# A change to a kernel

A Trainium2 kernel in raw Bass. Each change is traced through the code before it is run; then its result is given, and at the end why.

## The inputs

From the reference program:

~~~python
D_MODEL = 1024
BATCH = 1
SEQ = 1024
DEPTH = 1
DEC_BATCH = 8
DEC_SEQ = 1
PAST_LEN = 1024
PAGE_SIZE = 128
ATTN_HEADS = 16
ATTN_KV_HEADS = 4
HEAD_DIM = 64
ATTN_GROUP = ATTN_HEADS // ATTN_KV_HEADS
WINDOW = 128
ATTN_BLOCK = WINDOW
REL_BUCKETS = 32
REL_MAX_DIST = 128
RWKV_HEAD = 64
RWKV_HEADS = D_MODEL // RWKV_HEAD
RWKV_DIM = RWKV_HEADS * RWKV_HEAD
LORA_W = 64
LORA_A = 64
LORA_G = 128
RWKV_IN = 3 * RWKV_DIM + LORA_W + LORA_A + LORA_G
Q_DIM = ATTN_HEADS * HEAD_DIM
KV_DIM = ATTN_KV_HEADS * HEAD_DIM
IN_TOTAL = Q_DIM + 2 * KV_DIM + RWKV_IN + 2 * D_MODEL
PEER_HEADS = 8
N_KEYS = 128
N_EXPERTS = N_KEYS * N_KEYS
PEER_TOPK = 16
PEER_KEY_DIM = 128
PEER_HALF = PEER_KEY_DIM // 2
PEER_BLOCK = 128
LN_EPS = 1e-5
GN_EPS = 64e-5
DEEPNORM_ALPHA = (2.0 * DEPTH) ** 0.25
DEEPNORM_BETA = (8.0 * DEPTH) ** -0.25
kernel_name = "hybrid_swa_rwkv7_peer_step"
~~~

The reference program's inputs, by name, type and shape:

~~~text
x_prompt: float32 [1, 1024, 1024]
x_sample: float32 [8, 1, 1024]
cache_win_k: float32 [1, 8, 128, 4, 64]
cache_win_v: float32 [1, 8, 128, 4, 64]
state_wkv: float32 [1, 8, 16, 64, 64]
state_shift: float32 [1, 8, 3328]
rel_bias: float32 [32, 16]
w_in: float32 [1, 1024, 6912]
attn_sinks: float32 [1, 16]
w_branch_attn: float32 [1, 1024, 1024]
w_branch_rwkv: float32 [1, 1024, 1024]
w_out: float32 [1, 1024, 1024]
rwkv_mu: float32 [1, 3328]
rwkv_w0: float32 [1, 1024]
rwkv_w_up: float32 [1, 64, 1024]
rwkv_a0: float32 [1, 1024]
rwkv_a_up: float32 [1, 64, 1024]
rwkv_g_up: float32 [1, 128, 1024]
rwkv_k_k: float32 [1, 1024]
rwkv_k_a: float32 [1, 1024]
rwkv_r_k: float32 [1, 1024]
rwkv_lnx_g: float32 [1, 1024]
rwkv_lnx_b: float32 [1, 1024]
ln1_g: float32 [1, 1024]
ln1_b: float32 [1, 1024]
peer_q: float32 [1, 1024, 1024]
peer_keys: float32 [1, 8, 2, 128, 64]
peer_u: float32 [1, 16384, 1024]
peer_v: float32 [1, 16384, 1024]
ln2_g: float32 [1, 1024]
ln2_b: float32 [1, 1024]
~~~

## The kernel

This version passes the check below. Parts that the changes do not touch are left out, as marked.

~~~python
import math
from contextlib import ExitStack, contextmanager
import numpy as np
import concourse.bass as bass
from concourse import mybir
F32 = mybir.dt.float32
U32 = mybir.dt.uint32
ALU = mybir.AluOpType
ACT = mybir.ActivationFunctionType
AX_X = mybir.AxisListType.X
P = 128
DM = 1024
KT = DM // P
NP = 1024
# ... lines 15 to 20 left out
WIN = 128
NB = NP // WIN
NPAIR = NH // 2
# ... lines 24 to 30 left out
T_Q, T_K, T_V, T_XWA, T_XG, T_GA, T_GB, T_PAIR = 0, 8, 10, 12, 13, 14, 22, 30
N_PLAIN = T_PAIR
# ... lines 33 to 38 left out
PH, NKEY, TOPK = 8, 128, 16
SLOTS = PH * TOPK
CAND = [(i, TOPK // (i + 1)) for i in range(TOPK)]
NCAND = sum(n for _, n in CAND)
# ... lines 43 to 46 left out
NFIRST = sum((a1 - a0) * (b1 - b0) for a0, a1, b0, b1 in RUNS_FIRST)
PLACE = [sum(n for _, n in CAND[:a]) + b for a, b in BY_RANK]
assert sorted(PLACE) == list(range(NCAND)) and all((a + 1) * (b + 1) > FIRST8 for a, b in BY_RANK[NFIRST:])
LOW = -3.0e38
EARLY = [0, 1]
FETCHED_1 = [0, 1]
# ... lines 53 to 59 stand in the diff
TGW = 32
NTG = P // TGW
# ... lines 62 to 66 left out
assert NCH * PER_CHUNK < 1 << 24 and STREWN == DENSE[:1]
class Steps:
    def __init__(self, *names):
        self.at = {n: i + 1 for i, n in enumerate(names)}
        self.n = len(names)
        assert len(self.at) == self.n
    def after(self, name, turn=0):
        return turn * self.n + self.at[name]
class Part:
    def __init__(self, tag, t0, n, dec):
        self.tag, self.t0, self.n, self.dec = tag, t0, n, dec
        self.N = n + (NS if dec else 0)
        self.NB, self.NC, self.b0 = n // WIN, n // CL, t0 // WIN
        self.first, self.last = t0 == 0, t0 + n == NP
        self.spans = [(slice(0, n), slice(t0, t0 + n))] + ([(slice(n, self.N), slice(NP, NT))] if dec else [])
        self.ng = 1 if self.N <= 512 else 2
        self.gn = self.N // self.ng
        self.gz = self.gn if self.first else self.gn + 1
        self.z0 = 1 if self.first else 0
        self.x0 = 0 if self.first else t0 - 1
        self.xw = self.ng * self.gz
        self.zw = self.z0 + self.xw
        assert self.gn * self.ng == self.N and self.zw >= 1 + self.N
    def grouped(self, ap):
        return ap.rearrange("p (a b) -> p a b", a=self.ng)
PARTS = [Part("e_", 0, WIN * len(EARLY), True), Part("l_", WIN * len(EARLY), NP - WIN * len(EARLY), False)]
@contextmanager
def signals(nc, tag=""):
    made = []
    def sem(name):
        made.append(nc.alloc_semaphore(tag + name))
        return made[-1]
    yield sem
    nc.clear_and_free_semaphores(made)
# ... lines 101 to 103 left out
class Chooser:
    def __init__(self, nc, T, link, rows=P, heads=PH):
        self.V, self.dve, self.T, self.link, self.n = nc.vector, None, T, link, 0
        self.rows, self.heads, self.at_once = rows, heads, min(2, heads)
# ... lines 108 to 118 left out
    def row(self, n):
        c, x = n // self.heads, n % self.heads
        T = self.T
# ... lines 122 to 141 left out
    def best(self, x):
        T = self.T
        self.best16(T["cand"][:, x, :], T["c2"][:, :], T["fv"][:, x, :], T["fi"][:, x, :])
    def expert_of(self, x):
        V, T, H = self.V, self.T, self.at_once
# ... lines 147 to 191 left out
    def act(self, act, n):
        pass
# ... lines 194 to 199 left out
class Rows:
    def __init__(self, nc, A, sb, sem, blocks, later, h_also, RING, HB, LAG_W, LAG_V, first=None, begun=0):
        self.nc, self.A = nc, A
        self.blocks, self.later, self.hs = blocks, later, blocks + h_also
        self.RING, self.HB, self.LAG_W, self.LAG_V = RING, HB, LAG_W, LAG_V
        self.first, self.c0 = first, 0 if first is None else 1
        self.begun, self.b0 = begun, 1 if begun else 0
        self.NG = SLOTS // 4
        self.NGT = len(blocks) * self.NG
        self.TOTAL = self.NGT + LAG_V + 2
        self.T = A["tiles"]
        self.ring = sb("w_ring", [P, RING, DM])
        self.ln = sb("w_ln", [P, 2, DM])
        self.h = [sb(f"w_h{j}", [P, DM]) for j in range(HB)]
        self.yacc = [sb(f"w_yacc{j}", [P, DM]) for j in range(2)]
        self.dots, self.wts = sb("w_dots", [P, SLOTS]), sb("w_wts", [P, SLOTS])
        self.st, self.ag, self.rs = sb("w_st", [P, 2, 6]), sb("w_ag", [P, 2]), sb("w_rs", [P, 1])
        names = "ln_in used gelu_done var std y_done h_free sc_in scs_read fv_done fe_done idx_done link".split()
        self.S = {n: sem("w_" + n) for n in names}
        self.h_in, self.y_out = ([sem(f"w_{n}{j}") for j in range(2)] for n in ("h_in", "y_out"))
        self.got = [sem(f"w_got{r}") for r in range(RING)]
        self.ch = Chooser(nc, self.T, self.S["link"])
        self.sp_at = self.pool_at = self.act_at = self.dve_at = 0
# ... lines 223 to 227 left out
    def landed(self, q):
        return 16 * (q // self.RING + 1)
# ... lines 230 to 243 left out
    def begin(self, sp, done=0):
# ... lines 245 to 267 left out
    def pool(self, pool, n):
        for g in range(self.pool_at, min(self.pool_at + n, self.NGT + self.LAG_V)):
            if g % self.NG == 0 and g < self.NGT and g // self.NG + self.c0:
                pool.wait_ge(self.S["idx_done"], g // self.NG + self.c0)
# ... lines 272 to 286 left out
    def act(self, act, n):
        S, dots = self.S, self.dots
        for g in range(self.act_at, min(self.act_at + n, self.TOTAL)):
            x = g - 1
            if 0 <= x < self.NGT:
                o = slice(4 * (x % self.NG), 4 * (x % self.NG) + 4)
                act.wait_ge(S["used"], self.u_at(4 * x + 3) + 1)
                act.activation(dots[:, o], dots[:, o], ACT.Gelu).then_inc(S["gelu_done"], 1)
            b, x = g // self.NG, g % self.NG
            if x == self.LAG_V and b:
                act.wait_ge(S["var"], b)
                act.activation(self.rs[:, :], self.rs[:, :], ACT.Sqrt).then_inc(S["std"], 1)
            if x == 28 and b < len(self.blocks) and self.later[b] is not None:
                self.soften(act, b + self.c0, self.later[b])
        self.act_at += n
# ... lines 302 to 327 left out
    def dot(self, dve, n):
        b, q, s, V, ring = n // SLOTS, self.u_at(n), n % SLOTS, self.nc.vector, self.ring
        if s == 0:
            dve.wait_ge(self.h_in[b % self.HB], 16 * (b // self.HB + 1))
        dve.wait_ge(self.got[q % self.RING], self.landed(q))
# ... lines 333 to 339 left out
    def add(self, dve, n):
# ... lines 341 to 346 left out
        dve.wait_ge(self.got[q % self.RING], self.landed(q))
# ... lines 348 to 364 left out
        S, V = self.S, self.nc.vector
# ... lines 366 to 375 left out
        S, V = self.S, self.nc.vector
# ... lines 377 to 390 left out
def load_keys(sp, A, pt, held, kv_in):
    lo, at = (0, WIN) if pt.first else (pt.t0 - WIN, 0)
    for name, t in (("kT", T_K), ("vT", T_V)):
        sp.dma_start(held[name][:, :, at:], A["zT"][t:t + 2, :, lo:pt.t0 + pt.n].rearrange("t p c -> p t c")).then_inc(kv_in, 16)
# ... lines 395 to 400 stand in the diff
    NBUF = 2
    STEPS_ = pt.NB * UNITS
    SLOTS_ = STEPS_ + 2
    NBL, final, n = pt.NB, pt.last, pt.n
# ... lines 405 to 410 stand in the diff
    assert 0 <= more <= SLOTS_
    mid_of, end_of, o = [], [], 0
# ... lines 413 to 417 left out
    assert o == len(left)
# ... lines 419 to 436 left out
    with ExitStack() as ctx:
        xT, ident = A["sb_xT"], A["sb_ident"]
        sb = lambda x, s: ctx.enter_context(nc.sbuf_tensor(pt.tag + x, s, F32))
        psum = lambda x, s: ctx.enter_context(nc.psum_tensor(pt.tag + x, s, F32))
        x0 = pt.t0 - pt.x0
# ... lines 442 to 451 left out
        on = [sb(f"a_on{j}", [P, UN * HD]) for j in range(2)]
# ... lines 453 to 458 left out
        sem = ctx.enter_context(signals(nc, pt.tag))
        tab_in, ones_done, tab_psum, tab_done, tab_out = (sem("p_" + x) for x in ("tab_in", "ones_done", "tab_psum", "tab_done", "tab_out"))
        const_in, x_in, z_psum, z_sbuf = sem("p_const_in"), sem("p_x_in"), sem("p_z_psum"), sem("p_z_sbuf")
        two = lambda x: [sem(f"{x}{j}") for j in range(2)]
        w_in, z_out, q_in, at_out = [sem(f"p_w_in{j}") for j in range(3)], two("p_z_out"), two("a_q_in"), two("a_at_out")
# ... lines 464 to 466 left out
        PER_Z = 16 * len(pt.spans)
        zdec, znat = (sb("p_zdec", [P, NS, N_PLAIN]), sb("p_znat", [P, 2, P])) if pt.dec else (None, None)
        HALF = NS // 2
        assert HALF * N_PLAIN <= P
        zn_out, turned_pe, turned_act = sem("p_zn_out"), sem("p_turned_pe"), sem("p_turned_act")
        N_PRE = (2 if pt.first else 0) + 1
        V0 = 1 if pt.first else 0
        N_V = NBL + 1 - V0
        turned = [(vT, (b + V0) * WIN, t) for b in range(N_V) for t in range(2)] + [(kT, n, t) for t in range(2 if final else 0)]
        WPS = UN * 2 * WIN
# ... lines 477 to 483 stand in the diff
        block = ctx.enter_context(nc.Block())
# ... lines 485 to 502 stand in the diff
                for d, s in ((relb[0:REL_ROWS - 1, :], A["rel_bias"]), (oneh[:, :], A["onehot"])):
# ... lines 504 to 506 left out
                load_bias(sp, A, held, att_in)
# ... lines 508 to 518 stand in the diff
                    sp.wait_ge(tab_out, 16)
# ... lines 520 to 526 stand in the diff
                elif u < N_PLAIN:
                    share = slot_groups * (u + 1 - U0) // (N_PLAIN - U0)
                    bg.sp(sp, share - rows_of)
                    rows_of = share
                    while blocks < NBL and (u - U0 - 1) * NG >= (blocks - 1) * UNITS * len(left) // SLOTS_:
# ... lines 532 to 534 left out
            assert blocks == NBL
            if pt.first:
                sp.wait_ge(const_in, 48)
            if final:
                sp.wait_ge(pre_act, N_PRE_ACT)
                sp.dma_start(A["win_k_p"], knat[:, :]).then_inc(win_out, 16)
# ... lines 541 to 553 stand in the diff
                    mm = pe.matmul(zp[v % 2][:, 0:GN], w[u % 3][:, k, :], xT[:, k, x0 + g * GN:x0 + (g + 1) * GN],
                                   start=(k == 0), stop=(k == KT - 1))
# ... lines 556 to 562 stand in the diff
                    pe.wait_ge(tab_in, 32)
                    pe.wait_ge(ones_done, 1)
                    pe.matmul(tabp, relb[:, :], oneh[:, :], start=True, stop=True).then_inc(tab_psum, 1)
            if pt.first:
# ... lines 567 to 572 left out
            for s in range(SLOTS_):
# ... lines 574 to 598 left out
                if 0 <= m < STEPS_:
                    j, u = m // UNITS, m % UNITS
                    pe.wait_ge(act_done, AC.after(f"cp{m}"))
                    if m >= 1:
                        pe.wait_ge(dve_done, DV.after(f"on{m - 1}"))
# ... lines 604 to 611 left out
                if m >= 0:
                    pe.wait_ge(dve_done, DV.after(f"on{m}"))
                    if m >= 1:
                        pe.wait_ge(act_done, AC.after(f"ac{m - 1}"))
                    for x in range(2):
                        mm = pe.transpose(atp[:, 0, x, :], on[m % 2][:, x * P:(x + 1) * P], ident[:, :])
                    mm.then_inc(pe_done, 1)
# ... lines 619 to 625 stand in the diff
                mm.then_inc(turned_pe, 1)
# ... lines 627 to 636 stand in the diff
                if g < NG - 1:
                    return
# ... lines 639 to 648 stand in the diff
                    act.wait_ge(tab_psum, 1)
                    act.activation(tab[:, :], tabp, ACT.Copy).then_inc(tab_done, 1)
            act.wait_ge(pre_pe, 1)
            for j in range(2):
                w_ = min(WPS, len(turned) * P - j * WPS)
                wv = min(w_, 2 * N_V * P - j * WPS)
                if wv > 0:
                    a = V0 * NKV * HD + j * WPS
                    act.activation(vnat[:, :, :].rearrange("p a b -> p (a b)")[:, a:a + wv], flat[j][:, 0:wv], ACT.Copy).then_inc(pre_act, 1)
                if final and w_ > wv:
                    act.activation(knat[:, :], flat[j][:, wv:w_], ACT.Copy).then_inc(pre_act, 1)
            for s in range(SLOTS_):
                m = s - 1
                if 0 <= m < STEPS_:
# ... lines 663 to 665 left out
                    act.activation(PTs[m % 2][:, :, :, :], ptp[:, :, :, :], ACT.Copy).then_inc(act_done, 1)
# ... lines 667 to 675 left out
                if m >= 0:
# ... lines 677 to 680 left out
                    act.activation(aTs[m % 2][:, :, :], atp[:, 0, :, :], ACT.Copy).then_inc(act_done, 1)
                    act.wait_ge(act_done, AC.after(f"ac{m}"))
                    there = slice(pt.t0 + j * WIN, pt.t0 + (j + 1) * WIN)
                    act.dma_start(A["aT"][2 * u:2 * u + 2, :, there].rearrange("t p c -> p t c"), aTs[m % 2][:, :, :]).then_inc(at_out[m % 2], 16)
                for u, g in end_of[s]:
                    evacuate(u, g)
                if sum(halves[:s + 1]) // 2 > sum(halves[:s]) // 2:
                    bg.act(act, 1)
            if pt.dec:
                act.wait_ge(turned_pe, 1)
                act.activation(znat[0:HALF * N_PLAIN, :, :].rearrange("p a b -> p (a b)"), flat[0][0:HALF * N_PLAIN, 0:2 * P], ACT.Copy).then_inc(turned_act, 1)
                act.wait_ge(turned_act, 1)
                for b in range(NS):
# ... lines 694 to 700 stand in the diff
            if pt.first:
                pool.wait_ge(tab_done, 1)
                pool.dma_start(A["tab"], tab[:, :].unsqueeze(1).broadcast_to([NH, P, 3 * WIN])).then_inc(tab_out, 16)
                pool.wait_ge(tab_out, 16)
            bg.pool(pool, pre_groups + slot_groups)
        @block.vector
        def _(dve):
            V = nc.vector
            if pt.first:
# ... lines 710 to 750 left out
def project_pairs(nc, A, pt, bg, plan):
# ... lines 752 to 760 left out
    n, N, NG, GN, GZ, ZW, z0, NC = pt.n, pt.N, pt.ng, pt.gn, pt.gz, pt.zw, pt.z0, pt.NC
    NSP = len(pt.spans)
# ... lines 763 to 765 left out
    with ExitStack() as ctx:
        xT, ident, bd = A["sb_xT"], A["sb_ident"], A["sb_bd"]
        sb = lambda n, s: ctx.enter_context(nc.sbuf_tensor(pt.tag + n, s, F32))
        sem = ctx.enter_context(signals(nc, pt.tag))
# ... lines 770 to 799 left out
        w_in = [sem(f"q_w_in{j}") for j in range(3)]
# ... lines 801 to 817 left out
        def _(sp):
            for j, t in ((0, T_XWA), (1, T_XG)):
                sp.dma_start(z[j][:, z0:1 + n], A["zT"][t, :, pt.x0:pt.t0 + n]).then_inc(lora_in, 16)
                if dec:
                    sp.dma_start(z[j][:, 1 + n:1 + N], A["zT"][t, :, NP:]).then_inc(lora_in, 16)
            for d, s in ((prm[:, :, :], A["prm"]), (sh[:, :, :], A["shT"]), (mul_[:, :], A["mu_lora"])):
                sp.dma_start(d, s).then_inc(const_in, 16)
            def load(q, p):
                sp.dma_start(w[q][:, :, :], A["w_tiles"][T_PAIR + 3 * p + q]).then_inc(w_in[q], 16)
            def load_up(p):
                sp.dma_start(up[:, :, :], A["up"][p]).then_inc(up_in, 16)
            def store(p):
                sp.wait_ge(act_done, AC.after("g", p))
                for here, there in pt.spans:
                    sp.dma_start(A["gate"][p, :, there], gate[:, here]).then_inc(g_out, 16)
                for name, i in (("alpha", R_ALPHA), ("beta", R_BETA), ("kappa", R_KAPPA), ("rho", R_RHO),
# ... lines 834 to 836 left out
                    if name == "rho":
                        sp.wait_ge(dve_done, DV.after("dend", p))
                        sp.dma_start(A["dend"][p, :, pt.t0 // CL:pt.t0 // CL + NC], dend[:, :]).then_inc(d_out, 16)
# ... lines 840 to 842 left out
                for here, there in pt.spans:
                    sp.dma_start(A["bonus"][p, :, there], bonus[:, here]).then_inc(b_out, 16)
# ... lines 845 to 862 left out
        def _(pe):
# ... lines 864 to 892 left out
            for p in range(NPAIR):
# ... lines 894 to 901 left out
                if p:
                    pe.wait_ge(w_in[1], 16 * p)
                pe.wait_ge(act_done, AC.after("a", p))
                project(Q_PAIR_R, 0, pe_done, lambda: squares(p))
                pe.wait_ge(w_in[2], 16 * p + 16)
# ... lines 907 to 915 left out
                if p + 1 < NPAIR:
                    pe.wait_ge(w_in[0], 16 * p + 16)
# ... lines 918 to 928 left out
        def _(act):
            act.wait_ge(pre_dve, N_LORA)
            act.activation(lora[0][0:HD, :], z[0][0:HD, 1:1 + N], ACT.Tanh).then_inc(pre_act, 1)
            act.activation(lora[1][:, :], z[1][:, 1:1 + N], ACT.Tanh, scale=0.5).then_inc(pre_act, 1)
            act.wait_ge(pre_dve, N_PRE)
            def shift(q, p):
                at = {Q_PAIR_R: 0, Q_PAIR_K: 1, Q_PAIR_V: 2}[q] * NPAIR + p
                act.activation(final[:, at:at + 1], z[q][:, n:n + 1], ACT.Copy).then_inc(final_done, 1)
            def own(q, f, p, mu):
                return act.activation(f[:, :], z[q][:, 1:1 + N], ACT.Copy, scale=rest[:, p, mu:mu + 1])
            def k_evac(p):
                act.wait_ge(k_psum, p + 1)
                act.activation(of_z(0), zp[0][:, :, 0:GZ], ACT.Copy).then_inc(k_sbuf, 1)
# ... lines 942 to 948 left out
            for p in range(NPAIR):
# ... lines 950 to 958 left out
                act.activation(pt.grouped(gate[:, :]), zp[1][:, :, 0:GN], ACT.Copy).then_inc(act_done, 1)
                act.wait_ge(pe_done, PE.after("r", p))
                act.activation(of_z(1), zp[0][:, :, 0:GZ], ACT.Copy).then_inc(act_done, 1)
# ... lines 962 to 980 left out
                act.activation(of_z(2), zp[0][:, :, 0:GZ], ACT.Copy).then_inc(act_done, 1)
# ... lines 982 to 988 left out
                if dec:
# ... lines 990 to 992 left out
                    act.activation(rawn[:, :], tp[0][0:NS, 0:3 * P], ACT.Copy).then_inc(act_done, 1)
# ... lines 994 to 996 left out
            if pt.last:
                act.wait_ge(final_psum, 1)
                act.activation(finaln[:, :], sums[0:NLAST, P:2 * P], ACT.Copy).then_inc(final_sbuf, 1)
# ... lines 1000 to 1104 left out
def scan_pairs(nc, A, pt, bg, plan, side):
# ... lines 1106 to 1140 left out
    with ExitStack() as ctx:
        ident, bd, STc = A["sb_ident"], A["sb_bd"], A["sb_STc"]
        sb = lambda n, s: ctx.enter_context(nc.sbuf_tensor(pt.tag + n, s, F32))
        two = lambda n, s: [sb(f"{n}{j}", s) for j in range(2)]
        psum = lambda n, w: ctx.enter_context(nc.psum_tensor(pt.tag + n, [P, w], F32))
        sem = ctx.enter_context(signals(nc, pt.tag))
# ... lines 1147 to 1150 left out
        gate, bonus = (A["tiles"]["scs"][:, i, 0:n] for i in range(2))
# ... lines 1152 to 1160 left out
        ysb, sqy = [y0, y1], A["tiles"]["eq"][:, 0:HT]
# ... lines 1162 to 1188 left out
        def _(sp):
# ... lines 1190 to 1194 left out
            def load_late(p):
                sp.dma_start(rw[p % 2][:, R_RHO, :], A["rw"][p, R_RHO, :, tokens]).then_inc(rho_in[p % 2], 16)
                sp.dma_start(dend[p % 2][:, :], A["dend"][p, :, pt.t0 // CL:pt.t0 // CL + NC]).then_inc(rho_in[p % 2], 16)
# ... lines 1198 to 1205 left out
            def load_merge(p):
                first = A["sb_first"]
                for x, name in enumerate(("wba_tiles", "wbr_tiles")):
                    sp.dma_start(first["w"][x], A[name][0]).then_inc(merge_in, 16)
# ... lines 1210 to 1250 left out
        def _(pe):
# ... lines 1252 to 1311 left out
            def turn(p, j, more):
# ... lines 1313 to 1361 left out
        def _(act):
# ... lines 1363 to 1380 left out
            def turn(p, j, more):
# ... lines 1382 to 1395 left out
                if final:
# ... lines 1397 to 1399 left out
                    act.activation(fin[:, :], ups[:, 0:HD], ACT.Copy).then_inc(act_chain, 1)
# ... lines 1401 to 1413 left out
        def _(dve):
# ... lines 1415 to 1454 left out
            def turn(p, j, more):
# ... lines 1456 to 1497 left out
def merge(nc, A, pt, bg, plan, side):
    N, NG, GN, NSP = pt.N, pt.ng, pt.gn, len(pt.spans)
    with ExitStack() as ctx:
        sb = lambda x, s: ctx.enter_context(nc.sbuf_tensor(pt.tag + x, s, F32))
        sem = ctx.enter_context(signals(nc, pt.tag))
        bT = A["sb_bT"]
        src = [A["sb_aT"], bT]
        first = A["sb_first"]
# ... lines 1506 to 1511 left out
        w_in, product, opened, gated = each("w_in"), each("product"), each("opened"), each("gated")
# ... lines 1513 to 1520 left out
        def _(sp):
            def store(i):
                sp.wait_ge(summed[i % 2], i // 2 + 1)
                for here, there in pt.spans:
                    sp.dma_start(A["mT"][i, :, there], m[i % 2][:, here]).then_inc(m_out[i % 2], 16)
            for i in range(KT):
                j, r = i % 2, i // 2
                for x, name in enumerate(("wba_tiles", "wbr_tiles")):
                    if r:
                        sp.wait_ge(product[j][x], r)
                    if i:
                        sp.dma_start(w[j][x][:, :, :], A[name][i]).then_inc(w_in[j][x], 16)
                if r:
                    sp.wait_ge(summed[j], r)
                for x, t in enumerate((T_GA, T_GB) if i else ()):
                    for here, there in pt.spans:
                        sp.dma_start(g[j][x][:, here], A["zT"][i + t, :, there]).then_inc(g_in[j], 16)
# ... lines 1538 to 1553 left out
        def _(pe):
            side.turned(pe, by_pair)
            for i in range(KT):
                j, r = i % 2, i // 2
                for x in range(2):
                    if i:
                        pe.wait_ge(w_in[j][x], 16 * (r + j))
# ... lines 1561 to 1615 left out
class NoDecode:
    def banks(self, psum):
# ... lines 1618 to 1624 left out
    def pe(self, pe, p, c):
        pass
    def act(self, act, p):
        pass
# ... lines 1629 to 1636 left out
    def beside(self, pe):
# ... lines 1638 to 1642 left out
class Decode:
    R_, W_, K_, V_, KK_, KKA_ = range(6)
    BH, J = NS * NH, WIN + 1
    def __init__(self, nc, A, pt, ctx, sem):
        self.nc, self.A, self.pt, self.ident = nc, A, pt, A["sb_ident"]
        sb = lambda n, s: ctx.enter_context(nc.sbuf_tensor("d_" + n, s, F32))
        BH, J = self.BH, self.J
        self.DV = Steps("ones", "sink8", "sT0", "sT1", "qk", "self", "s_own", "s_raw", "s", "mx", "ms", "nm", "sd", "den", "rec", "p", "ov",
                        "mu", "mun", "yc", "y2", "var", "tv", "ri", "yn", "b0", "b1", "b2", "b3")
        self.PL = Steps("t0", "h32", "h16", "h8", "h4", "h2", "h1", "Sw", "t1", "S1", "t2", "S2", "t3", "y32", "y16", "y8", "y4", "y2", "y1")
        self.PE = Steps("bias", "sc", "tp", "pT", "o", "yT")
        self.AC = Steps("p", "es", "pT", "oT", "std", "aT")
        self.relb, self.oneh = sb("relb", [REL_ROWS, BH]), sb("oneh", [REL_ROWS, 3 * WIN])
        self.sinks, self.sink8 = sb("sinks", [P, 1]), sb("sink8", [P, 1])
        self.qT, self.oT = sb("qT", [P, KT, NS]), sb("oT", [P, KT, NS])
        self.kc, self.vc, self.S = sb("kc", [P, NS, 2, WIN]), sb("vc", [P, NS, NKV * HD]), sb("S", [P, HD, HD])
        self.qn, self.kn, self.vn = sb("qn", [P, HD]), sb("kn", [P, HD]), sb("vn", [P, HD])
        self.sT, self.s, self.pT = sb("sT", [P, BH]), sb("s", [P, J]), sb("pT", [P, BH])
        small = sb("small", [P, 16])
        self.small = small
        self.mx, self.ms, self.nm, self.sd, self.es, self.sums, self.den, self.own, self.mu, self.var = (small[:, i:i + 1] for i in range(10))
        self.vec, self.tmp = sb("vec", [P, 6, HD]), sb("tmp", [P, HD, HD])
        self.sa, self.y, self.y2 = sb("sa", [P, HD]), sb("y", [P, HD]), sb("y2", [P, HD])
        self.yrow = sb("yrow", [NS, DM])
        self.prm = sb("prm", [P, NPAIR, NPRM])
        self.gate, self.bonus = sb("gate", [P, NPAIR, NS]), sb("bonus", [P, NPAIR, NS])
        names = "att_in own_in rwkv_in y_out y_in caches_out kc_in vc_in S_in prm_in pe_done act_done dve_done pool_done".split()
        self.Q = {n: sem("d_" + n) for n in names}
        self.N_OWN = 5 * NS
    def banks(self, psum):
# ... lines 1673 to 1680 left out
        A, Q = self.A, self.Q
# ... lines 1682 to 1684 left out
        A, Q, zn = self.A, self.Q, self.A["zn"]
# ... lines 1686 to 1702 left out
        A, Q, zn, G, PL = self.A, self.Q, self.A["zn"], self.nc.gpsimd, self.PL
        S, tmp, vec, sa = self.S, self.tmp, self.vec, self.sa
# ... lines 1705 to 1717 left out
        do("t0", G.tensor_tensor(tmp[:, :, :], S[:, :, :], over_v(self.KK_), ALU.mult))
# ... lines 1719 to 1735 left out
    def pe(self, pe, p, c):
        Q, DV, AC, ident = self.Q, self.DV, self.AC, self.ident
        done, halves = Q["pe_done"], [slice(h * HD, (h + 1) * HD) for h in range(2)]
        if (p, c) == (1, 1):
            pe.wait_ge(Q["att_in"], 16 * 4)
            pe.matmul(self.bp, self.relb[:, :], self.oneh[:, WIN - 1:2 * WIN], start=True, stop=True).then_inc(done, 1)
            pe.wait_ge(Q["kc_in"], 16)
        if (1, 1) <= (p, c) <= (2, 0):
            first = 2 * (c - 1) if c else 6
            for b in range(first, first + 2):
                for g in range(2):
                    for h, o in enumerate(halves):
                        mm = pe.matmul(self.sc[h][:, b * KT + 4 * g:b * KT + 4 * g + 4], self.kc[o, b, g, :],
                                       self.qT[o, 4 * g:4 * g + 4, b], start=True, stop=True)
            if first == 6:
                mm.then_inc(done, 1)
        if (p, c) == (3, 0):
            pe.wait_ge(Q["dve_done"], DV.after("sT1"))
            pe.transpose(self.tp, self.sT[:, :], ident[:, :]).then_inc(done, 1)
        if (p, c) == (5, 0):
            pe.wait_ge(Q["dve_done"], DV.after("ov"))
            pe.transpose(self.pp, self.s[:, 0:WIN], ident[:, :]).then_inc(done, 1)
        if p == 6:
            if c == 0:
                pe.wait_ge(Q["act_done"], AC.after("pT"))
                pe.wait_ge(Q["vc_in"], 16)
                by_head = ident[:, :].rearrange("p (b t h) -> p h t b", b=NS, t=KT, h=2)
                for h, o in enumerate(halves):
                    pe.matmul(self.op[o, :].rearrange("p (t b) -> p t b", b=NS), self.vn[:, :], by_head[:, h], start=True, stop=False)
            for b in range(2 * c, 2 * c + 2):
                for g in range(2):
                    for h, o in enumerate(halves):
                        kv, at = 2 * g + h, b * NH + 8 * g + h
                        dst = self.op[o, :].rearrange("p (t b) -> p t b", b=NS)[:, 4 * g:4 * g + 4, b]
                        mm = pe.matmul(dst, self.vc[:, b, kv * HD:(kv + 1) * HD], self.pT[:, at:at + 7:2], start=False, stop=(b == NS - 1 and g == 1))
            if c == 3:
                mm.then_inc(done, 1)
    def act(self, act, p):
        Q, DV, PE, AC = self.Q, self.DV, self.PE, self.AC
        done = Q["act_done"]
        if p == 3:
            act.wait_ge(Q["dve_done"], DV.after("sd"))
            act.activation(self.s[:, :], self.s[:, :], ACT.Exp, bias=self.nm, scale=HD ** -0.5, accum_out=self.sums).then_inc(done, 1)
            act.activation(self.es, self.sd, ACT.Exp).then_inc(done, 1)
        if p == 5:
            act.wait_ge(Q["pe_done"], PE.after("pT"))
            act.activation(self.pT[:, :], self.pp, ACT.Copy).then_inc(done, 1)
        if p == 6:
            act.wait_ge(Q["pe_done"], PE.after("o"))
            act.activation(self.oT[:, :, :], self.op.rearrange("p (t b) -> p t b", b=NS), ACT.Copy).then_inc(done, 1)
            act.wait_ge(Q["dve_done"], DV.after("tv"))
            act.activation(self.var, self.var, ACT.Sqrt).then_inc(done, 1)
# ... lines 1788 to 1818 left out
    def place(self, act, aT):
        act.wait_ge(self.Q["act_done"], self.AC.after("oT"))
        act.activation(aT[:, :, self.pt.n:], self.oT[:, :, :], ACT.Copy).then_inc(self.Q["act_done"], 1)
# ... lines 1822 to 1846 left out
    def beside(self, pe):
# ... lines 1848 to 1859 left out
def fronts(nc, A, tag, blocks, picks, strewn, scat, ahead, last, last_q, few=False, begun=None, dec_rows=False):
# ... lines 1861 to 1866 left out
    with ExitStack() as ctx:
        ident = A["sb_ident"]
        sb = lambda n, s, d=F32: ctx.enter_context(nc.sbuf_tensor(tag + n, s, d))
        sem = ctx.enter_context(signals(nc, tag))
        psum = lambda n, w: ctx.enter_context(nc.psum_tensor(tag + n, [P, w], F32))
# ... lines 1872 to 1880 left out
        T = A["tiles"]
# ... lines 1882 to 1887 left out
        stage = [A["sb_share"][:, j * NKEY * TGW:(j + 1) * NKEY * TGW].rearrange("p (i t) -> p i t", t=TGW) for j in range(2)] if scat else None
        if strewn:
# ... lines 1890 to 1895 stand in the diff
                 "d_dot d_gelu d_w d_sum d_y d_var d_std d_done d_ln_in d_h_in d_out few_fv few_fe few_done few_out few_in few_read begun_in strewn_done strewn_out").split()
        S = {n: sem("f_" + n) for n in names}
        g_out = A["g_out"]
        x_in, h_out = ([sem(f"f_{n}{j}") for j in range(2)] for n in ("x_in", "h_out"))
        d_got, d_hb_in = ([sem(f"f_{n}{j}") for j in range(NS if dec_rows else 0)] for n in ("d_got", "d_hb_in"))
        if few:
            F = few_tiles(T)
            few_gate, few_idx = sb("f_few_gate", [NS * PH, 1, TOPK]), sb("f_few_idx", [NS * PH, TOPK], U32)
        if dec_rows:
            d_row = [stage[q // 4][:, :, :].rearrange("p i t -> p (i t)")[:, (q % 4) * DM:(q % 4 + 1) * DM] for q in range(NS)]
            d_big = A["sb_big"][:, KT * ND * P:KT * ND * P + 3 * DM].rearrange("p (a b) -> p a b", a=3)
# ... lines 1907 to 1918 left out
        def _(sp):
            def load(i):
                if i >= 2:
                    sp.wait_ge(S["mixed"], i - 1)
                sp.dma_start(mTb[i % 2][:, :, :], A["mT"][:, :, blocks[i] * P:(blocks[i] + 1) * P].rearrange("t p c -> p t c")).then_inc(m_in[i % 2], 16)
            def load_h(i):
# ... lines 1925 to 1927 left out
                sp.dma_start(h[i % 2][:, :], A["x_pad"][blocks[i]]).then_inc(x_in[i % 2], 16)
# ... lines 1929 to 1942 left out
            load(1)
            load_h(1)
            sp.dma_start(keys[:, :, :], A["keysT"]).then_inc(S["const_in"], 16)
            sp.dma_start(T["iota"][:, :], A["iota"]).then_inc(S["iota_in"], 16)
            if dec_rows:
# ... lines 1948 to 1953 stand in the diff
                if t >= 3:
                    sp.wait_ge(S["d_dot"], t - 2)
# ... lines 1956 to 1959 left out
            for i in range(NF):
                if i + 2 < NF:
                    load(i + 2)
# ... lines 1963 to 1991 left out
            n_ahead += last(sp, S["ahead_in"])
            sp.wait_ge(S["q_psum"], NF)
# ... lines 1994 to 1999 stand in the diff
                if c == 0:
# ... lines 2001 to 2064 left out
            def beside(a, q):
# ... lines 2066 to 2084 left out
                    token_sums()
            for k in range(NSC):
# ... lines 2087 to 2092 stand in the diff
                pool.wait_ge(S["few_in"], 32)
                pool.wait_ge(S["const_in"], 16 * (KT + 1))
# ... lines 2095 to 2112 left out
        def _(act):
# ... lines 2114 to 2116 left out
            def turned(i):
# ... lines 2118 to 2120 left out
                act.activation(hT_of(i), tqps[:, :].rearrange("p (a b) -> p a b", b=P), ACT.Copy).then_inc(S["hT_done"], 1)
            def query(i):
# ... lines 2123 to 2125 left out
                act.activation(qT[:, :, :].rearrange("p a b -> p (a b)"), tqps[:, :], ACT.Copy).then_inc(S["q_done"], 1)
            def scores(i, c):
# ... lines 2128 to 2130 left out
                act.activation((T["scs"] if i < direct else sco)[:, c, :], sps[:, :], ACT.Copy).then_inc(S["sc_done"], 1)
# ... lines 2132 to 2139 left out
            def weigh(k, q):
                if q == 0:
                    act.wait_ge(S["idx_psum"], k + 1)
                    act.activation(byslot[:, 3, :], gps[0][:, 2 * P:3 * P], ACT.Copy, scale=-1.0).then_inc(S["away_done"], 1)
                    act.activation(byslot[:, 0:3, :].rearrange("p a b -> p (a b)"), gps[0][:, 0:3 * P], ACT.Copy).then_inc(S["byslot_done"], 1)
# ... lines 2145 to 2159 left out
            def evacuate(k, q):
# ... lines 2161 to 2167 left out
                act.activation(stage[u % 2][:, :, o:o + PER].rearrange("p i t -> p t i"),
                               gps[q % 2][:, :].rearrange("p (t i) -> p t i", t=PER), ACT.Copy).then_inc(S["g_done"], 1)
# ... lines 2170 to 2174 left out
            def beside(k, q):
# ... lines 2176 to 2203 left out
            for k in range(NSC):
                if k:
                    deviation(UP + k)
                for q in range(TURNS):
# ... lines 2208 to 2210 left out
                    if dec_rows and k == 0 and q == 9:
                        act.wait_ge(S["d_var"], 1)
# ... lines 2213 to 2218 stand in the diff
        def _(dve):
            V = nc.vector
# ... lines 2221 to 2226 left out
            def norm(i):
                hi = h[i % 2]
                dve.wait_ge(S["mixed"], i + 1)
                if i:
                    dve.wait_ge(x_in[i % 2], 16 * (i // 2 + i % 2))
# ... lines 2232 to 2242 left out
            def choose(k, x):
# ... lines 2244 to 2252 left out
                if x == 26:
# ... lines 2254 to 2264 left out
                    if k < NST:
                        chunk = T["fi"][:, :, :].rearrange("p a b -> p (a b)")
                        at, here = T["ef"][:, :, :].rearrange("p a b -> p (a b)"), T["iota"][:, NKEY + NCAND:NKEY + NCAND + 1]
# ... lines 2268 to 2379 left out
def experts(nc, A):
    RING = 10
    PERC = len(FETCHED_2) * SLOTS // 4 // NCH
    with ExitStack() as ctx:
        ident = A["sb_ident"]
        sb = lambda n, s, d=F32: ctx.enter_context(nc.sbuf_tensor(n, s, d))
        sem = ctx.enter_context(signals(nc))
        psum = lambda n, w: ctx.enter_context(nc.psum_tensor(n, [P, w], F32))
# ... lines 2388 to 2404 left out
        S = {n: sem("x_" + n) for n in names}
# ... lines 2406 to 2411 left out
        before = lambda e: 1 if e % 2 and e // 2 < PERC else 0
        behind = lambda k: len(range(CH // 2 + k, PERC, ND))
        assert sum(before(e) for e in range(CH)) + sum(behind(k) for k in range(ND)) == PERC
# ... lines 2415 to 2486 left out
        def _(act):
            def moments(k):
                one = slice(k, k + 1)
                act.wait_ge(S["v_psum"], ND * (NCH - 1) + k + 1)
                act.activation(acc[:, k, :], vps[k][:, :], ACT.Copy, accum_out=nm3[:, one]).then_inc(S["moments"], 1)
                act.wait_ge(S["moments"], 3 * k + 1)
                act.activation(nm3[:, one], nm3[:, one], ACT.Copy, scale=-1.0 / DM).then_inc(S["moments"], 1)
# ... lines 2494 to 2498 left out
            act.activation(scaled_ident[:, :], ident[:, :], ACT.Copy, scale=ALPHA).then_inc(S["ident_done"], 1)
# ... lines 2500 to 2547 left out
def program(nc, A, phases=99):
# ... lines 2549 to 2556 stand in the diff
        return 1
    def u_ahead(sp, sem):
# ... lines 2559 to 2564 left out
        return CH // QUAD
    none_ahead = lambda sp, sem: 0
# ... lines 2567 to 2576 stand in the diff
    def mixed(pt, bg, plan, c4, c5, side):
        with ExitStack() as c3:
            n, N, W = pt.n, pt.N, KT * P
            kept = c3.enter_context(nc.sbuf_tensor(pt.tag + "c_kept", [P, max((N_RW + 6) * n, KT * N + 2 * W + 2 * N)], F32))
            A["sb_kept"], A["sb_aT"] = kept, kept[:, 0:KT * N].rearrange("p (k x) -> p k x", k=KT)
            A["sb_first"] = {"w": [kept[:, KT * N + x * W:KT * N + (x + 1) * W].rearrange("p (k x) -> p k x", k=KT) for x in range(2)],
                             "g": [kept[:, KT * N + 2 * W + x * N:KT * N + 2 * W + (x + 1) * N] for x in range(2)]}
            with ExitStack() as c2:
                A["sb_powers"] = c2.enter_context(nc.sbuf_tensor(pt.tag + "c_powers", [P, 4 * n], F32, side="right"))
                scan_pairs(nc, A, pt, bg, plan, side)
            A["sb_wo"] = c4.enter_context(nc.sbuf_tensor(pt.tag + "c_wo", [P, KT, DM], F32, side="right"))
            A["sb_mT0"] = c5.enter_context(nc.sbuf_tensor(pt.tag + "c_mT0", [P, KT, P], F32, side="right"))
# ... lines 2589 to 2594 stand in the diff
        held = lambda n, s, d=F32: ctx.enter_context(nc.sbuf_tensor(n, s, d))
        A["sb_ident"], A["sb_bd"], A["sb_eye2"] = held("c_ident", [P, P]), held("c_bd", [P, P]), held("c_eye2", [P, HD])
        A["sb_STc"] = held("c_STc", [P, NPAIR, HD])
        A["sb_big"] = held("c_big", [P, KT * max(pt.xw for pt in PARTS)])
# ... lines 2599 to 2601 left out
        A["tiles"] = choice_tiles(lambda n, s, d=F32: held("k_" + n, s, d))
        with ExitStack() as c4, ExitStack() as c5:
            trunk(PARTS[0], none, nothing, c4, c5)
            A["sb_v"] = c4.enter_context(nc.sbuf_tensor("e_c_v", [P, CH, DM], F32))
# ... lines 2606 to 2630 left out
        A[name] = nc.dram_tensor("s_" + name, shape, F32).ap()
# ... lines 2632 to 2637 left out
def layouts(x):
# ... lines 2639 to 2648 left out
    pair = []
# ... lines 2650 to 2654 left out
    tiles = lambda m: np.ascontiguousarray(m.reshape(KT, P, -1, P).transpose(2, 1, 0, 3))
# ... lines 2656 to 2663 left out
        "w_tiles": tiles(w[:, cols]),
# ... lines 2665 to 2672 left out
    for pt in PARTS:
# ... lines 2674 to 2721 left out
    A = {n: nc.dram_tensor(n, a.shape, mybir.dt.from_np(a.dtype), kind="ExternalInput").ap() for n, a in arrays.items()}
    for n, shape in _OUTS:
        A[n] = nc.dram_tensor(n, shape, F32, kind="ExternalOutput").ap()
# ... lines 2725 to 2731 left out
~~~

## The check

Each version is built for the chip and then run in the instruction-level simulator with its race detector on. The run must end, and the outputs must be finite and agree with the reference within bounds. A version can fail by a data race, a semaphore race, a deadlock, NaN or inf, wrong values, a read of memory that it has not written, or a refusal by the build. The simulator fills memory that was never written with NaN and refuses most reads of bytes that still belong to an earlier tile.

## Change 1, to the kernel above

~~~diff
--- before.py
+++ after.py
@@ -53,7 +53,8 @@
 DENSE = [2, 3, 4]
 STREWN = DENSE[:1]
 FETCHED_2 = [5, 6, 7]
-BEGUN, FEW_AT = 16, 7
+BEGUN, FEW_AT = 20, 7
+AHEAD = 3
 ND = len(DENSE)
 CH = 8
 NCH = NKEY // CH
@@ -395,6 +396,58 @@
 def load_bias(sp, A, held, att_in):
     src = bass.AP(A["tab"].tensor, WIN - 1, [[3 * WIN - 1, P], [P * 3 * WIN, NH], [1, 2 * WIN]])
     sp.dma_start(held["bias"][:, :, :], src).then_inc(att_in, 16)
+class NoTiles:
+    def load(self, sp):
+        pass
+    def pe(self, pe, x_in):
+        pass
+    def act(self, act):
+        pass
+    def landed(self, sp):
+        pass
+class FirstTiles:
+    def __init__(self, A, pt, sb, sem, banks):
+        self.A, self.pt, self.banks = A, pt, banks
+        self.w = A["next_w"]
+        self.xT = A["sb_big"][:, 0:KT * pt.xw].rearrange("p (k x) -> p k x", k=KT)
+        self.z = [sb(f"t_z{j}", [P, pt.N]) for j in range(2)]
+        self.w_in, self.w_next, self.z_psum, self.z_sbuf = sem("t_w_in"), sem("t_w_next"), sem("t_z_psum"), sem("t_z_sbuf")
+        self.z_out = [sem(f"t_z_out{j}") for j in range(2)]
+        assert len(pt.spans) == 1 and AHEAD <= 3 and pt.gn <= 512
+    def load(self, sp):
+        for u in range(AHEAD):
+            sp.dma_start(self.w[u][:, :, :], self.A["w_tiles"][u]).then_inc(self.w_in, 16)
+    def pe(self, pe, x_in):
+        pt = self.pt
+        x0 = pt.t0 - pt.x0
+        pe.wait_ge(x_in, 16)
+        pe.wait_ge(self.w_in, 16 * AHEAD)
+        for u in range(AHEAD):
+            for g in range(pt.ng):
+                v = pt.ng * u + g
+                if v >= 2:
+                    pe.wait_ge(self.z_sbuf, v - 1)
+                for k in range(KT):
+                    mm = pe.matmul(self.banks[v % 2][:, 0:pt.gn], self.w[u][:, k, :], self.xT[:, k, x0 + g * pt.gn:x0 + (g + 1) * pt.gn],
+                                   start=(k == 0), stop=(k == KT - 1))
+                mm.then_inc(self.z_psum, 1)
+    def act(self, act):
+        pt, A = self.pt, self.A
+        here, there = pt.spans[0]
+        for u in range(AHEAD):
+            for g in range(pt.ng):
+                v = pt.ng * u + g
+                act.wait_ge(self.z_psum, v + 1)
+                if u >= 2 and g == 0:
+                    act.wait_ge(self.z_out[u % 2], 16 * (u // 2))
+                act.activation(self.z[u % 2][:, g * pt.gn:(g + 1) * pt.gn], self.banks[v % 2][:, 0:pt.gn], ACT.Copy).then_inc(self.z_sbuf, 1)
+            act.wait_ge(self.z_sbuf, v + 1)
+            act.dma_start(self.w[u][:, :, :], A["w_tiles"][u + AHEAD]).then_inc(self.w_next, 16)
+            act.dma_start(A["zT"][u, :, there], self.z[u % 2][:, here]).then_inc(self.z_out[u % 2], 16)
+    def landed(self, sp):
+        sp.wait_ge(self.w_next, 16 * AHEAD)
+        for j in range(2):
+            sp.wait_ge(self.z_out[j], 16 * len(range(j, AHEAD, 2)))
 def project_attend(nc, A, pt, bg, plan):
     UN = 4
     UNITS = NH // UN
@@ -405,6 +458,10 @@
     NG, GN, N = pt.ng, pt.gn, pt.N
     LAST_Q = T_V + 2
     U0 = LAST_Q + (4 if pt.first else 3)
+    U1 = 0 if pt.first else AHEAD
+    W1 = U1 + 3 if U1 else 0
+    assert U1 % 3 == 0
+    made = lambda j, u: len(range(U1 + (j - U1) % 2, u, 2))
     Q_AT, BIAS_AT, KV_AT = T_Q + KT + 2, T_Q + KT + 4, LAST_Q + 2
     left = [(u, g) for u in range(U0, N_PLAIN) for g in range(NG)]
     more = len(left) - SLOTS_
@@ -477,7 +534,7 @@
         N_PRE_ACT = (2 if 2 * N_V * P > WPS else 1) + (1 if final else 0)
         flat = [scp[:, :, :].rearrange("p a b -> p (a b)"), ptp[:, :, :, :].rearrange("p a b c -> p (a b c)")]
         assert len(turned) * P <= 2 * WPS and GN <= 512
-        pre_groups = sum(plan["groups"](u) for u in range(U0))
+        pre_groups = sum(plan["groups"](u) for u in range(U1, U0))
         halves = [plan["slot"](s) for s in range(SLOTS_)]
         slot_groups = sum(halves) // 2
         assert sum(halves) % 2 == 0
@@ -485,18 +542,17 @@
         @block.sync
         def _(sp):
             def load(u):
-                if u >= 3:
-                    sp.wait_ge(z_psum, NG * (u - 2))
+                if u >= U1 + 3:
+                    sp.wait_ge(z_psum, NG * (u - 2 - U1))
                 sp.dma_start(w[u % 3][:, :, :], A["w_tiles"][u]).then_inc(w_in[u % 3], 16)
             def load_q(j):
                 sp.dma_start(q[j % NBUF][:, :, :], A["zT"][T_Q:T_Q + KT, :, pt.t0 + j * WIN:pt.t0 + (j + 1) * WIN]
                              .rearrange("t p c -> p t c")).then_inc(q_in[j % NBUF], 16)
-            load(0)
             if pt.first:
+                load(0)
                 sp.dma_start(xT[:, :, :], A["xT_" + pt.tag]).then_inc(x_in, 16)
-            load(1)
-            load(2)
-            if pt.first:
+                load(1)
+                load(2)
                 sp.dma_start(ident[:, :], A["ident"]).then_inc(const_in, 16)
                 sp.dma_start(A["sb_bd"][:, :], A["bd"]).then_inc(const_in, 16)
                 sp.dma_start(A["sb_eye2"][:, :], A["eye2"]).then_inc(const_in, 16)
@@ -508,11 +564,11 @@
             sp.dma_start(sinks[:, :], A["sinks"]).then_inc(sink_in, 16)
             sp.dma_start(pen[:, :], A["pen"]).then_inc(sink_in, 16)
             blocks, rows_of = NBUF, 0
-            for u in range(3, N_PLAIN + 2):
+            for u in range(U1 + 3, N_PLAIN + 2):
                 load(u)
                 if u == Q_AT:
                     for j in range(2):
-                        sp.wait_ge(z_out[j], PER_Z * (KT // 2))
+                        sp.wait_ge(z_out[j], PER_Z * made(j, KT))
                 if Q_AT <= u < Q_AT + NBUF:
                     load_q(u - Q_AT)
                 if u == BIAS_AT and pt.first:
@@ -520,7 +576,7 @@
                     load_bias(sp, A, held, att_in)
                 if u == KV_AT:
                     for j in range(2):
-                        sp.wait_ge(z_out[j], PER_Z * (LAST_Q // 2))
+                        sp.wait_ge(z_out[j], PER_Z * made(j, LAST_Q))
                     load_keys(sp, A, pt, held, kv_in)
                 if u < U0:
                     bg.sp(sp, plan["groups"](u))
@@ -541,13 +597,13 @@
                 sp.dma_start(A["win_v_p"], vnat[:, NBL, :]).then_inc(win_out, 16)
                 sp.wait_ge(win_out, 32)
             for j in range(2):
-                sp.wait_ge(w_in[j], 16 * (N_PLAIN // 3 + 1))
+                sp.wait_ge(w_in[j], 16 * len(range(W1 + j, N_PLAIN + 2, 3)))
         @block.tensor
         def _(pe):
             def unit(u, g):
-                v = NG * u + g
-                if g == 0:
-                    pe.wait_ge(w_in[u % 3], 16 * (u // 3) + 16)
+                v = NG * (u - U1) + g
+                if g == 0 and u >= W1:
+                    pe.wait_ge(w_in[u % 3], 16 * len(range(W1 + u % 3, u + 1, 3)))
                 if v >= 2:
                     pe.wait_ge(z_sbuf, v - 1)
                 for k in range(KT):
@@ -556,7 +612,7 @@
                 mm.then_inc(z_psum, 1)
             if pt.first:
                 pe.wait_ge(x_in, 16)
-            for u in range(U0):
+            for u in range(U1, U0):
                 for g in range(NG):
                     unit(u, g)
                 if pt.first and u == 3:
@@ -619,7 +675,7 @@
                 for u, g in end_of[s]:
                     unit(u, g)
             if pt.dec:
-                pe.wait_ge(z_sbuf, NG * N_PLAIN)
+                pe.wait_ge(z_sbuf, NG * (N_PLAIN - U1))
                 for x in range(2):
                     mm = pe.transpose(flat[0][0:HALF * N_PLAIN, x * P:(x + 1) * P],
                                       zdec[:, x * HALF:(x + 1) * HALF, :].rearrange("p b u -> p (b u)"), ident[:, :])
@@ -627,10 +683,10 @@
         @block.scalar
         def _(act):
             def evacuate(u, g):
-                j, v = u % 2, NG * u + g
+                j, v = u % 2, NG * (u - U1) + g
                 act.wait_ge(z_psum, v + 1)
-                if u >= 2 and g == 0:
-                    act.wait_ge(z_out[j], PER_Z * (u // 2))
+                if u >= U1 + 2 and g == 0:
+                    act.wait_ge(z_out[j], PER_Z * made(j, u))
                 if pt.dec:
                     act.activation(zdec[:, :, u], zp[v % 2][:, n:N], ACT.Copy)
                 act.activation(z[j][:, g * GN:(g + 1) * GN], zp[v % 2][:, 0:GN], ACT.Copy).then_inc(z_sbuf, 1)
@@ -639,10 +695,10 @@
                 act.wait_ge(z_sbuf, v + 1)
                 for here, there in pt.spans:
                     act.dma_start(A["zT"][u, :, there], z[j][:, here]).then_inc(z_out[j], 16)
-            for u in range(U0):
+            for u in range(U1, U0):
                 for g in range(NG):
                     evacuate(u, g)
-                if u == 2:
+                if u == U1 + 2:
                     bg.begin_act(act)
                 bg.act(act, plan["groups"](u))
                 if pt.first and u == 3:
@@ -694,7 +750,7 @@
                     act.dma_start(A["zn"][b, 0:N_PLAIN, :], znat[b % HALF * N_PLAIN:(b % HALF + 1) * N_PLAIN, b // HALF, :]).then_inc(zn_out, 16)
                 act.wait_ge(zn_out, 16 * NS)
             for j in range(2):
-                act.wait_ge(z_out[j], PER_Z * (N_PLAIN // 2))
+                act.wait_ge(z_out[j], PER_Z * made(j, N_PLAIN))
                 act.wait_ge(at_out[j], 16 * len(range(j, STEPS_, 2)))
         @block.gpsimd
         def _(pool):
@@ -1890,6 +1946,7 @@
             at_u, at_gate = sb("f_at_u", [P, SLOTS], U32), sb("f_at_gate", [P, PH, TOPK])
         fps, tqps, sps = psum("f_fps", 1024), psum("f_tqps", 1024), psum("f_sps", 1024)
         gps = [psum(f"f_gps{j}", 512) for j in range(2)]
+        tiles = FirstTiles(A, PARTS[1], sb, sem, gps) if few else NoTiles()
         m_in = [sem(f"f_m_in{j}") for j in range(2)]
         names = ("const_in iota_in ln_in mixed h0_done var_done std_done h_done hT_psum hT_done q_psum q_done sc_psum "
                  "sc_done sc_out ahead_in sc_in scs_read fv_done fe_done idx_done idx_psum byslot_done away_done one_done two_done g_psum g_done link "
@@ -1948,6 +2005,7 @@
                 for to, kept in ((A["sb_didx"], A["d_idx"]), (A["sb_dgate"], A["d_gate"])):
                     sp.dma_start(to[:, :], kept.rearrange("(t h) r -> (h r) t", t=NS), allow_slow_non_contiguous=True).then_inc(S["few_in"], 16)
             n_ahead = ahead(sp, S["ahead_in"])
+            tiles.load(sp)
             if few:
                 sp.dma_start(A["G"][:, :, 0:NTG * CH * TGW], A["zeros"].unsqueeze(0).broadcast_to([NCH, P, NTG * CH * TGW])).then_inc(A["zeroed"], 16)
             def load_token(t):
@@ -1994,6 +2052,7 @@
             n_ahead += last_q(sp, S["ahead_in"])
             if n_ahead:
                 sp.wait_ge(S["ahead_in"], 16 * n_ahead)
+            tiles.landed(sp)
         @block.tensor
         def _(pe):
             def mix(i, c):
@@ -2087,6 +2146,7 @@
                 for q in range(TURNS):
                     scatter(k, q)
                     beside(UP + k, q)
+            tiles.pe(pe, S["ahead_in"])
         @block.gpsimd
         def _(pool):
             if dec_rows:
@@ -2213,6 +2273,7 @@
                         act.activation(d_rs[0:NS, :], d_rs[0:NS, :], ACT.Sqrt).then_inc(S["d_std"], 1)
                     beside(k, q)
                 evacuate(k, TURNS - 1)
+            tiles.act(act)
             for j in range(2):
                 act.wait_ge(h_out[j], 16 * len(range(j, NF, 2)))
         @block.vector
@@ -2549,8 +2610,8 @@
     none = NoRows()
     nothing = {"groups": lambda u: 0, "slot": lambda s: 0, "pair": lambda p: 0, "turn": 0, "act": lambda c: 0, "dve0": lambda c: 0, "dve1": lambda c: 0,
                "lead": 0, "group": lambda i: 0, "rest": 0}
-    beside = {"groups": lambda u: 1 if 3 <= u < 13 and u != 10 else 0, "slot": lambda s: 2 if s % 7 == 3 else 1,
-              "pair": lambda p: 0 if p == NPAIR - 1 else 2 if p % 2 else 1, "turn": 3, "act": lambda c: 1 if c in (3, 7, 11) else 0,
+    beside = {"groups": lambda u: 1 if 5 <= u < 15 and u != 10 else 0, "slot": lambda s: 1,
+              "pair": lambda p: 0 if p == NPAIR - 1 else 1 if p in (2, 6) else 2, "turn": 3, "act": lambda c: 1 if c in (3, 7, 11) else 0,
               "dve0": lambda c: 1, "dve1": lambda c: 1, "lead": 1, "group": lambda i: 0 if i == KT - 1 else 1 if i % 2 else 2, "rest": 20}
     def x_ahead(sp, sem):
         sp.dma_start(wide(PARTS[1].xw), A["xT_l_"]).then_inc(sem, 16)
@@ -2567,10 +2628,15 @@
     wide = lambda width: A["sb_big"][:, 0:KT * width].rearrange("p (k x) -> p k x", k=KT)
     def trunk(pt, bg, plan, c4, c5):
         A["sb_xT"] = wide(pt.xw)
+        ring = lambda c, name, **on: [c.enter_context(nc.sbuf_tensor(f"{name}{j}", [P, KT, P], F32, **on)) for j in range(3)]
         with ExitStack() as c1:
-            A["sb_w"] = [c1.enter_context(nc.sbuf_tensor(pt.tag + f"c_w{j}", [P, KT, P], F32)) for j in range(3)]
+            A["sb_w"] = ring(c1, "e_c_w") if pt.first else A["next_w"]
             project_attend(nc, A, pt, bg, plan)
             project_pairs(nc, A, pt, bg, plan)
+        if pt.first:
+            A["next_w"] = ring(c0, "l_c_w", side="right")
+        else:
+            c0.close()
         A["sb_bT"] = wide(pt.N)
         with ExitStack() as c1:
             mixed(pt, bg, plan, c4, c5, Decode(nc, A, pt, c1, c1.enter_context(signals(nc, pt.tag))) if pt.dec else NoDecode())
@@ -2589,6 +2655,7 @@
             A["sb_h0"] = c5.enter_context(nc.sbuf_tensor(pt.tag + "c_h0", [P, DM], F32, side="right"))
             merge(nc, A, pt, bg, plan, side)
     with ExitStack() as ctx:
+        c0 = ExitStack()
         A["passed"] = ctx.enter_context(nc.semaphore("c_passed"))
         A["g_out"] = [ctx.enter_context(nc.semaphore(f"c_g_out{j}")) for j in range(2)]
         A["zeroed"] = ctx.enter_context(nc.semaphore("c_zeroed"))
~~~

### Trace

1. The diff, hunk by hunk.
 - `BEGUN` goes 16 -> 20; `AHEAD = 3` is new.
 - `NoTiles` and `FirstTiles` are new: weight ring `next_w`, `xT` in `sb_big`, two `t_z` buffers, semaphores `t_w_in`, `t_w_next`, `t_z_psum`, `t_z_sbuf`, `t_z_out0/1`, and two `gps` PSUM banks.
 - `project_attend` gains `U1`, `W1`, `made`, and rebased counts of `w_in`, `z_psum`, `z_sbuf`, `z_out`. The initial loads move under `pt.first`.
 - SP, PE and ACT loops start at `U1+3`, `U1`, `U1`; `begin_act` moves to `U1+2`.
 - `fronts` calls `tiles.load`, `tiles.pe`, `tiles.act`, `tiles.landed`.
 - `beside` changes its `groups`, `slot` and `pair` shares.
 - `trunk` allocates `next_w` on the right in `c0`, closed in the late part.

2. Shapes. The late part has n = N = 768, ng = 2, gn = 384, gz = 385, xw = 770, x0 = 1. The last `xT` column read is 768 (the slice ends at 1 + 768 = 769), inside 770. Each product is 384 fp32, 1536 bytes, one 2 KiB bank. `len(pt.spans) == 1` holds.

3. `FirstTiles` by hand. SP loads tiles 0, 1, 2, raising `w_in` to 48; PE waits for 48, the full total, so no partial count is used. v runs 0..5. v=0 and v=1 write `gps[0]`, `gps[1]`; v=2 waits `z_sbuf >= 1`, which evacuated v=0; v=5 waits 4, which evacuated v=3. ACT waits `z_psum >= v+1` before each read. For u=2 it waits `z_out[0] >= 16`, the store of u=0, before overwriting `t_z0`. The store follows `act.wait_ge(self.z_sbuf, v + 1)`. Both directions are closed.

4. Does ACT's refill of `w[u]` with tile u+3 race with the matmuls? It comes after `z_psum >= 2u+2`, completion of the last matmul of unit u. The Trainium skill's tensor engine page states that matmuls complete in program order, so all sixteen reads are over. `landed` waits `w_next >= 48`, `z_out[0] >= 32`, `z_out[1] >= 16`: the complete totals for three refills, stores u=0,2 and store u=1.

5. Can `pe.wait_ge(x_in, 16)` be met by another increment of `ahead_in`? `x_ahead` issues one DMA on its semaphore and returns 1, and `none_ahead` returns 0. The calls that choose them are left out. The printed names put `x_ahead` in the early fronts, since it writes the late `xT`. If it is the sole user, 16 is its full count. SP does not need `tiles.pe` before issuing `last` or `last_q`; those precede `landed`, so no cycle shows.

6. Does `tiles.pe` overwrite `gps` while ACT still reads a scatter result? Scatter runs in `for k in range(NSC)`, and `tiles` is active only under `few`. Strewn block 2 is outside `EARLY = [0, 1]`, so the early fronts appear to have no scatter; the defining lines are left out. The printed `gps` readers on ACT all precede `tiles.act`, and belong to `weigh` or `evacuate`. No conflict follows from the printed lines.

7. Late ring at entry: `w[0..2]` hold tiles 3, 4, 5. U1=3, W1=6. PE units 3, 4, 5 skip `w_in`, their bytes having landed before the fronts ended. SP's first load is u=6: it waits `z_psum >= 2*(6-2-3) = 2`, both halves of unit 3, and fills `w[0]`. PE unit 6 waits 16*len(range(6,7,3)) = 16. Unit 17 uses `w[2]`: range(8,18,3) has 4 entries, 64; loads 8, 11, 14, 17 agree. Last, u=31 waits `z_psum >= 52`, through unit 28, the previous tenant of `w[1]`. Final waits are 144 for both j: loads 6..30 and 7..31, nine each. In the early part the same expressions give 11 each, equal to the old 30//3+1.

8. `made`, late. j=1 starts at 3, j=0 at 4. Evacuating unit 3 or 4 does not wait. Unit 5 waits made(1,5)=1, the store of 3. At `Q_AT`=10, made(1,8)=3 (3,5,7) and made(0,8)=2 (4,6). At the end, j=0 has 13 (4..28) and j=1 has 14 (3..29). Each new store follows a wait for its predecessor, so totals stay ordered. Early values are u//2 as before. Query tiles 0, 1, 2 of `zT` come from `FirstTiles`, landed already. z parity v = 2*(u-3)+g starts at bank 0; ACT and PE use the same v.

9. Shares. Old groups are 3..9, 11, 12, nine; new ones are 5..9, 11..14, nine, and `pre_groups` over 3..14 is nine. SLOTS_ is 6*4+2 = 26. Old slot sum is 26+4 = 30, 15 groups; the new sum is 26, even, 13 groups. Pairs: old 4*1+3*2 = 10, new 2*1+5*2 = 12. Both sum to 25.

10. Does SP issue all nine groups? Its loop begins at u=6, so `bg.sp` for u=5 is never called: SP performs 8, while PE's part of the plan, ACT and Pool count 9. SP therefore runs one group behind: 21 against 22 at the end of attention. Could another engine wait inside that block for an SP action of group 21? `dot` waits on `h_in` only at the first slot of a row block, groups 0 and 32. The later boundaries, 34 after the pairs and 56 after the lead group and 21 turn groups, leave SP's missing group at 33 and 55, neither a multiple of 32. SP's y stores depend on `LAG_V`, whose value and the body of `Rows.sp` are left out. Merge assigns more than the remainder (`"rest": 20`), which absorbs one group at the end. No printed wait falls in the gap, but it remains a hazard.

11. `BEGUN = 20`: the lines that use it are left out.

12. Space. `next_w` is 12 KiB and `t_z` is 6 KiB per partition in the early fronts; the total cannot be formed. The right stack holds `next_w` beneath `c_powers`, `c_wo`, `c_mT0`, `c_h0` of the early part. `c0.close()` runs after late `project_pairs` and before the late right-side tensors, so the order is last in, first out provided the early contexts have closed. `FirstTiles` loads the new region after earlier blocks ended. `project_pairs` still finds tiles 30, 31 in `w[0]`, `w[1]`.

13. Weighing. The riskiest new access is the refill of `w[u]` under the matmuls, closed by `act.wait_ge(self.z_psum, v + 1)`. The SP lag of one group is real, but meets no visible wait; a hang from it, and an overflow of space, remain the residual risks. The forecast is a pass.

Verdict before the run: it passes the check (chance of passing: 71 in 100).

### Result

The version deadlocked.

~~~text
DeadlockException: Deadlock detected!
simulate(): machine quiescent with 41 timeline(s) still parked — deadlock:
  Core 0: PE waits for DVE, DVE waits for SP, SP waits for PE.
  Core 0: PE is stuck at I-13212 (Matmult, kernel.py:933): l_q_
~~~

## Trying a fix

Step 10 found SP's uncalled `groups(5)`, but checked only phase ends. In `l_q_`, DVE reaches group 32 in pair 5; SP has finished only 0..31. DVE likely waits on `h_in`, SP on PE, PE (kernel.py:933) on DVE. SP must receive the skipped group.

~~~diff
--- before.py
+++ after.py
@@ -580,5 +580,5 @@
                     load_keys(sp, A, pt, held, kv_in)
                 if u < U0:
-                    bg.sp(sp, plan["groups"](u))
+                    bg.sp(sp, sum(plan["groups"](x) for x in range(U1 if u == U1 + 3 else u, u + 1)))
                 elif u < N_PLAIN:
                     share = slot_groups * (u + 1 - U0) // (N_PLAIN - U0)
~~~

At u=6 SP now issues the groups of units 3 to 6, two in all, so it totals nine before the slots and 22 after them. Pair 5 then includes group 32 on SP as on DVE. The early plan still sums to zero, and no allocation or semaphore is added. The remaining risk is a left-out wait in `Rows.sp`, or a later fault in the merge that the deadlock hid. Chance of passing: 87 in 100.

The patched version passed the check.

The pass confirms that handing SP the skipped share ends the deadlock; the patched version was not run on a chip. It cures the fault, keeps the plan that starts at 5, adds no wait and gives up nothing of the change. The run does not show which semaphore DVE waited for: `h_in` was a guess at left-out lines, and so is the placing of groups inside a pair. No other printed sum over `groups` needs mending.

## Why change 1 failed

Every engine that carries row work must be handed its share without first having to wait, directly or through other engines, for the engine that waits for that share. The rule comes from the code: SP, Pool, ACT and DVE each keep a counter in `Rows`, and each counter moves only by what that engine is handed. Of these moves only `self.act_at += n` is printed; the others are inferred from it and from the alike bounds in `pool`. Before the change the first share was at u=3, where SP's loop also began. In-order streams waiting in this cycle would hang a chip too, by the code's semaphores.

The trace in hindsight. Step 10 found the cause: "`bg.sp` for u=5 is never called: SP performs 8". It then closed it with "No printed wait falls in the gap", although the body of `Rows.sp` and many of DVE's row lines are left out, so the printed waits were not all of them. It also counted PE among the engines with a share of row groups, for which `Rows` keeps no counter. The boundary figures were taken at phase ends, whereas SP lags inside every phase. The pairs take the count from 22 to 34 and so cross 32, so even the `h_in` wait that the step named could not be ruled out. The verdict should have rested on the mismatch with `bg.act`, driven by the same plan.

Step 13 called the lag "real" and still gave 71.

To carry over. When a change moves the start of one engine's loop that hands out shares of background work, sum the plan over each engine's own range; treat unequal sums as a likely deadlock, even if only some of the waits are printed.
